# Two-layer transformer trunk with mixed-branch mixer, dense FFN and routed experts

A Trainium2 kernel in Tile, and a series of changes to it. Each change is traced through the code, then its result is given.

The kernel keeps the residual `xs` in SBUF and runs two layers, each a mixer followed by a dense FFN (layer 0) or a mixture of experts (layer 1). Weights arrive by DMA through a `Stream`, which splits each piece into `hi` and `lo` float32r parts for three-pass matmuls (`mm3`); the last `NSLIM` experts use the raw fp32 pieces instead. In `moe`, expert 0 is handled first and the others in the order `ranks` gives: `select` builds one-hot selections, `gather` collects tokens into a `Tokens` buffer, `up`, `g_T` and `down` run chunk by chunk with `down` one chunk behind, and `scatter` adds the result into `xs`. Tokens beyond an expert's capacity are handled by `overflow` inside `with tc.If(top > 0):`. Tile pools with one to a few slots per tag hold the buffers, and the framework's tracked dependencies and slot releases order the engines under `tc.manual_schedule()`.

## The inputs

The reference program's inputs, by name, type and shape:

~~~text
x: float32 [1, 256, 1024]
bias_table: float32 [32, 8]
mix_norm_g: float32 [2, 1024]
w_in: float32 [2, 1024, 6656]
conv_w: float32 [2, 3, 256]
pool_w: float32 [2, 4, 64, 64]
pool_scale: float32 [2, 256]
diff_lambda: float32 [2, 4, 32]
diff_subln_g: float32 [2, 64]
branch_proj: float32 [2, 4, 256, 1024]
w_out: float32 [2, 1024, 1024]
ffn_norm_g: float32 [2, 1024]
dense_w1: float32 [1, 1024, 2816]
dense_w3: float32 [1, 1024, 2816]
dense_w2: float32 [1, 2816, 1024]
moe_router: float32 [1, 1024, 8]
moe_w1: float32 [1, 8, 1024, 3584]
moe_w3: float32 [1, 8, 1024, 3584]
moe_w2: float32 [1, 8, 3584, 1024]
final_norm_g: float32 [1024]
~~~

## The kernel

This version passes the check below. Parts that the changes do not touch are left out, as marked.

~~~python
import math
from contextlib import ExitStack
import numpy as np
import concourse.bass as bass
import concourse.tile as tile
from concourse import mybir
F32 = mybir.dt.float32
F32R = mybir.dt.float32r
BF16 = mybir.dt.bfloat16
I32 = mybir.dt.int32
U32 = mybir.dt.uint32
AF = mybir.ActivationFunctionType
ALU = mybir.AluOpType
AX = mybir.AxisListType
PSUM = bass.MemoryType.PSUM
DRAM = bass.MemoryType.DRAM
P = 128
D = 1024
S = 256
KC = D // P
NT = S // P
DEPTH = 2
BW = 256
FF = 2816
NE = 8
FE = 3584
CHUNKS = ((0, 1024), (1024, 1024), (2048, 1024), (3072, 512))
NSLIM = 2
SLIM = 64
GROUPS = ((0,), (1, 2), (3, 4), (5,), (6,), (7,))
NBUCKET = 32
MAXDIST = 128
POOL_WINDOWS = (2, 4, 8, 16)
NEG = -1e30
RMS_EPS = 1e-6
ROOT_D = 32.0
SUBLN_EPS = 1e-5
LAM_INIT = [0.8 - 0.6 * math.exp(-0.3 * i) for i in range(DEPTH)]
EXT = 384
RAW_BUFS = 3
SPLIT_BUFS = 3
RAW2_BUFS = 5
RAW3_BUFS = 3
NRAW = RAW3_BUFS + RAW2_BUFS + 1 + RAW_BUFS
FINE = 2
C_U, C_IOTA, C_IOTA2, C_I8, C_KEY, C_CAP = 0, 128, 256, 384, 392, 400
NCONST = 408
M_J, M_CNT = 0, 128
NMIX = M_CNT + 2 * S
def cap(slot):
    return SLIM if slot >= NE - NSLIM else P
def _consts():
    c = np.zeros((P, NCONST), np.float32)
    c[:, C_U:C_U + P] = np.triu(np.ones((P, P)), 1)
    c[:, C_IOTA:C_IOTA + P] = np.arange(1, P + 1)
    c[:, C_IOTA2:C_IOTA2 + P] = np.tile(np.arange(1, SLIM + 1), P // SLIM)
# ... lines 57 to 60 left out
def _mixer_consts():
    c = np.zeros((P, NMIX), np.float32)
    c[:, M_J:M_J + P] = np.eye(P)[::-1]
    for g, w in enumerate(POOL_WINDOWS):
        cnt = np.minimum(np.arange(1, S + 1), w).astype(np.float32)
        r = (g % 2) * 64
# ... lines 67 to 79 left out
class Stream:
    def __init__(self, nc, split_pool, specs, raws, fine=(), whole=None):
        self.nc, self.sp, self.specs, self.raws, self.fine = nc, split_pool, specs, raws, fine
        self.whole = len(specs) if whole is None else whole
        self.nfree = 0
        self.made = []
        self.open = None
        self.nraw = 0
        self.nsplit = 0
        self.ntake = 0
    def load(self, n=1):
        for _ in range(n):
            if self.nraw == len(self.specs):
                return
            ap = self.specs[self.nraw]
            ap = ap() if callable(ap) else ap
            pool, tag = self.raws[self.nraw % len(self.raws)]
            a = ap.shape[1]
            t = pool.tile([P, 2048], F32, name="raw", tag=tag)
# ... lines 99 to 104 left out
    def start(self, parts):
        t, a = self.made[self.nsplit]
        hi = self.sp.tile([P, 2048], F32R, name="whi", tag="whi")
        lo = self.sp.tile([P, 2048], F32R, name="wlo", tag="wlo")
        n = 2048 // parts
        self.open = t, a, hi, lo, [slice(q * n, (q + 1) * n) for q in range(parts)]
    def high(self, q):
        t, a, hi, lo, cols = self.open
        self.nc.scalar.copy(out=hi[:, cols[q]], in_=t[:, cols[q]])
    def low(self, q, eng=None):
        t, a, hi, lo, cols = self.open
        (eng or self.nc.vector).tensor_sub(lo[:, cols[q]], t[:, cols[q]], hi[:, cols[q]])
# ... lines 117 to 122 left out
    def free(self):
        self.nfree += 1
        self.load(self.nfree + len(self.raws) - self.nraw)
# ... lines 126 to 137 left out
    def split(self):
        self.begin()
        self.finish()
    def ahead(self, n):
        while self.nsplit < min(self.ntake + n, self.whole):
            self.split()
# ... lines 144 to 152 left out
def trunk(tc, x, bias_table, mix_norm_g, w_in, conv_w, pool_w, pool_scale, diff_lambda, diff_subln_g,
# ... lines 154 to 157 left out
    with ctx:
        ctx.enter_context(tc.manual_schedule())
        cp = ctx.enter_context(tc.tile_pool(name="cp", bufs=1))
        prec = ctx.enter_context(ExitStack())
        pre = prec.enter_context(tc.tile_pool(name="pre", bufs=1, side="right"))
        dp = ctx.enter_context(tc.tile_pool(name="dp", bufs=1, space=DRAM))
        psw = ctx.enter_context(tc.tile_pool(name="psw", bufs=4, space=PSUM))
        psac = ctx.enter_context(ExitStack())
        psa = psac.enter_context(tc.tile_pool(name="psa", bufs=4, space=PSUM))
        rawp = ctx.enter_context(tc.tile_pool(name="rawp", bufs=RAW_BUFS))
        spl = ctx.enter_context(tc.tile_pool(name="spl", bufs=SPLIT_BUFS))
        np_ = ctx.enter_context(tc.tile_pool(name="np", bufs=1))
        hp = ctx.enter_context(tc.tile_pool(name="hp", bufs=1))
        sm = ctx.enter_context(tc.tile_pool(name="sm", bufs=4))
        def wk(name="wk"):
            return psw.tile([P, 512], F32, name=name, tag="wk")
        def acc(name="acc"):
            return psa.tile([P, 512], F32, name=name, tag="acc")
        mm = nc.tensor.matmul
        def mm3(o, lhs, rhs, first, last):
            mm(o, lhsT=lhs[0], rhs=rhs[0], start=first, stop=False)
            mm(o, lhsT=lhs[0], rhs=rhs[1], start=False, stop=False)
            mm(o, lhsT=lhs[1], rhs=rhs[0], start=False, stop=last)
        def copy_act(o, i):
            nc.scalar.copy(out=o, in_=i)
        xs = cp.tile([P, NT, D], F32, name="xs")
        ident = cp.tile([P, P], F32, name="ident")
# ... lines 185 to 190 left out
        def win_spec(l, c0):
            return w_in[l].rearrange("(k p) n -> p k n", p=P)[:, :, c0:c0 + 256]
# ... lines 193 to 215 left out
        cst = cp.tile([P, NCONST], F32, name="cst")
        mhalf = cp.tile([P, 8], F32, name="mhalf")
        nc.vector.memset(mhalf, -0.5)
        onesb = cp.tile([P, P], BF16, name="onesb")
        nc.vector.memset(onesb, 1.0)
        warm = cp.tile([P, 8], F32, name="warm")
        nc.scalar.activation(out=warm, in_=mhalf, func=AF.Square)
        vrow = pre.tile([32, P], F32, name="vrow")
# ... lines 224 to 226 left out
        vrow2 = pre.tile([18, P], F32, name="vrow2")
        cmx = pre.tile([P, NMIX], F32, name="cmx")
        tab = pre.tile([NBUCKET + 1, 8], F32, name="tab")
        pw = pre.tile([P, DEPTH, 2, 64], F32, name="pw")
        dl = pre.tile([P, DEPTH, 4, 32], F32, name="dl")
        rt = cp.tile([P, KC, NE], F32, name="rt")
# ... lines 233 to 249 left out
        upperb = cp.tile([P, P], BF16, name="upperb")
        upad = pre.tile([P, 2, 2 + S], F32, name="upad")
        nc.vector.memset(upad, 0.0)
        ppad = pre.tile([P, 2, 16 + S], F32, name="ppad")
        nc.vector.memset(ppad, 0.0)
        vecs = cp.tile([P, 50], F32, name="vecs")
        sg = cp.tile([P, DEPTH], F32, name="sg")
        neglam = cp.tile([P, DEPTH], F32, name="neglam")
        bias = pre.tile([P, 8, S], F32, name="bias")
        def new_ss():
            return sm.tile([P, 2], F32, name="ss", tag="ss")
        def split_pair(pool, shape, tag, bufs=None):
            return (pool.tile(shape, F32R, name=tag + "h", tag=tag + "h", bufs=bufs),
                    pool.tile(shape, F32R, name=tag + "l", tag=tag + "l", bufs=bufs))
        def keep_warm(n):
            pt = wk("kw")
            for _ in range(n):
                mm(pt[:, 0:P], lhsT=onesb, rhs=onesb, start=True, stop=True)
        def sumsq(t, n, ss):
            junk = np_.tile([P, 512], BF16, name="junk", tag="junk", bufs=1)
            nc.scalar.activation(out=junk, in_=xs[:, t, n * 512:(n + 1) * 512], func=AF.Square,
                                 accum_out=ss[:, n:n + 1])
        def rstd(ss, r=None):
            v = sm.tile([P, 1], F32, name="v", tag="v")
            nc.vector.tensor_scalar(out=v, in0=ss[:, 1:2], scalar1=ss[:, 0:1], scalar2=D * RMS_EPS, op0=ALU.add,
                                    op1=ALU.add)
            if r is None:
                r = sm.tile([P, 1], F32, name="r", tag="r")
            nc.gpsimd.tensor_tensor(out=r, in0=v, in1=mhalf[:, 0:1], op=ALU.pow)
            return r
        def norm_head(ss):
            return diag(rstd(ss))
        def diag(r):
            dg = pre.tile([P, P], F32, name="dg", tag="dg", bufs=2)
            nc.vector.tensor_scalar(out=dg, in0=ident, scalar1=r, scalar2=ROOT_D, op0=ALU.mult, op1=ALU.mult)
            return dg
# ... lines 286 to 291 left out
        def residual(t, n, pt):
            o = xs[:, t, n * 512:(n + 1) * 512]
            nc.vector.tensor_add(o, o, pt)
        class Norm:
            def __init__(self, row, tag):
                self.row = row
                self.hT = split_pair(hp, [P, KC, S], tag)
                self.ss = [new_ss() for _ in range(NT)]
                self.dg = [None] * NT
                self.h = {}
            def part(self, t, n):
                sumsq(t, n, self.ss[t])
                if n == 0:
                    return []
                self.dg[t] = norm_head(self.ss[t])
                return [(4, lambda: self.high(t, 0)), (5, lambda: self.high(t, 1)), (6, lambda: self.low(t, 0))]
            def scale(self):
                pass
            def part_of(self, t, b):
                return slice(None), slice(4 * b, 4 * b + 4), slice(t * P, (t + 1) * P)
            def high(self, t, b):
                pt = norm_rows(t, self.dg[t], b)
                g = vecs[:, self.row + 4 * b:self.row + 4 * b + 4].unsqueeze(2).to_broadcast([P, 4, P])
                h = pre.tile([P, 4, P], F32, name="h32", tag="h32", bufs=4)
# ... lines 316 to 318 left out
            def low(self, t, b):
                o = self.part_of(t, b)
                nc.vector.tensor_sub(self.hT[1][o], self.h.pop((t, b)), self.hT[0][o])
            def close(self, t, n, pt, st):
                residual(t, n, pt)
                sumsq(t, n, self.ss[t])
                self.low(0, 1)
                for q in range(1, 4):
                    st.high(q)
                r = rstd(self.ss[t])
                st.low(0)
                self.dg[t] = diag(r)
                for q in range(1, 4):
                    st.low(q)
                st.done()
# ... lines 334 to 370 left out
        def setup_bias(mx, oh):
            pe_ = wk("pe")
            mm(pe_[0:8, 0:EXT], lhsT=tab, rhs=oh, start=True, stop=True)
            ext = mx.tile([8, EXT], F32, name="ext", tag="lg", bufs=2)
            nc.vector.tensor_copy(out=ext, in_=pe_[0:8, 0:EXT])
            scr = dp.tile([8, EXT], F32, name="scr")
            nc.gpsimd.dma_start(out=scr, in_=ext)
            hk = mx.tile([P, 8, S], F32, name="hk", tag="mg")
# ... lines 379 to 381 left out
        def setup_bias2(hk):
            for q in range(4):
                pb = wk("pb")
                mm(pb, lhsT=cmx[:, M_J:M_J + P], rhs=hk[:, 2 * q:2 * q + 2, :], start=True, stop=True)
                nc.vector.tensor_copy(out=bias[:, 2 * q:2 * q + 2, :], in_=pb.rearrange("p (h s) -> p h s", h=2))
        def setup_lam(mx):
# ... lines 388 to 395 left out
            pr = mx.tile([P, DEPTH, 2, 32], F32, name="pr", tag="lg", bufs=2)
            nc.vector.tensor_mul(pr, dl[:, :, 0:4:2, :], dl[:, :, 1:4:2, :])
            sl = sm.tile([P, DEPTH, 2], F32, name="sl", tag="sl", bufs=1)
            nc.vector.tensor_reduce(out=sl, in_=pr, axis=AX.X, op=ALU.add)
            el = sm.tile([P, DEPTH, 2], F32, name="el", tag="el", bufs=1)
# ... lines 401 to 410 left out
        def rows_N(pt, w, hT, t):
            for k in range(KC):
                c = slice(t * P, (t + 1) * P)
                mm3(pt[:, t * BW:(t + 1) * BW], (hT[0][:, k, c], hT[1][:, k, c]),
                    (w[0][:, k, :], w[1][:, k, :]), k == 0, k == KC - 1)
        def mixer(l, mx, nxt, mtag, spare, idle):
            hT = nxt.hT
            if l == 0:
                oh = mx.tile([NBUCKET + 1, EXT], F32, name="oh", tag="lg", bufs=2)
                small_loads(oh)
            def proj_T(w):
                pt = wk("pj")
                rows_T(pt, w, hT)
                return pt
            u = {}
            y = [None] * 4
            def scores(q, k, os_, kk, c, h):
                maps = len(os_)
                rs = sm.tile([P, 2, 2], F32, name="rs", tag="rs")
                sx = sm.tile([P, 2, 2], F32, name="sx", tag="sx")
                nm = sm.tile([P, 2, 2], F32, name="nm", tag="nm")
# ... lines 432 to 438 left out
                for m in range(maps):
                    lg = mx.tile([P, P + S], F32, name="lg", tag="lg", bufs=2)
# ... lines 441 to 445 left out
                for m in range(maps):
                    p = mx.tile([P, P + S], F32, name="p", tag="p", bufs=3)
# ... lines 448 to 452 left out
            def transposed(p):
# ... lines 454 to 457 left out
                pT = mx.tile([P, 3 * P], F32, name="pT", tag="pT", bufs=2)
# ... lines 459 to 464 left out
                def norm():
                    nc.vector.reciprocal(rs[:, 0, :], sx[:, 0, :])
                    nc.vector.tensor_scalar_mul(p[:, 0:P], p[:, 0:P], rs[:, 0, 0:1])
                    nc.vector.tensor_scalar_mul(p[:, P:], p[:, P:], rs[:, 0, 1:2])
                return norm
            def a_T(h):
                stt["a", h] = transposed(stt["a", h])
# ... lines 472 to 495 left out
            def d_T(h):
                stt["d", h] = transposed(stt["d", h])
            def d_V(h):
                pT = stt.pop(("d", h))
                if "od" not in u:
                    u["od"] = mx.tile([P, NT, BW], F32, name="od", tag="od")
# ... lines 502 to 508 left out
            def d_N():
                od = u["od"]
                sq = mx.tile([P, 512], F32, name="sq", tag="s1")
                nc.vector.tensor_mul(sq, od.rearrange("p t c -> p (t c)"), od.rearrange("p t c -> p (t c)"))
                v8 = sm.tile([P, 8], F32, name="v8", tag="v8", bufs=1)
                nc.vector.tensor_reduce(out=v8, in_=sq.rearrange("p (a d) -> p a d", d=64), axis=AX.X, op=ALU.add)
                nc.vector.tensor_scalar(out=v8, in0=v8, scalar1=1.0 / 64, scalar2=SUBLN_EPS, op0=ALU.mult, op1=ALU.add)
                r8 = sm.tile([P, 8], F32, name="r8", tag="r8", bufs=1)
                nc.gpsimd.tensor_tensor(out=r8, in0=v8, in1=mhalf, op=ALU.pow)
                def rest():
                    on = mx.tile([P, 512], F32, name="on", tag="s2")
# ... lines 520 to 536 left out
            def pool_sums():
                W = 16 + S
                s1 = mx.tile([P, 2, W], F32, name="s1", tag="s1")
                nc.gpsimd.tensor_add(s1[:, :, 1:], ppad[:, :, 1:], ppad[:, :, :W - 1])
                s2 = mx.tile([P, 2, W], F32, name="s2", tag="s2")
                nc.gpsimd.tensor_add(s2[:, :, 3:], s1[:, :, 3:], s1[:, :, 1:W - 2])
                pl = mx.tile([P, 2, S], F32, name="pl", tag="t2", bufs=5)
# ... lines 544 to 568 left out
            def conv():
                cv = mx.tile([P, 2, S], F32, name="cv", tag="t2", bufs=5)
# ... lines 571 to 609 left out
            for name in mix_names:
                w = None if begun else st.take(0)
                after = []
                if name in ("va", "vd"):
                    pt = begun.pop(0)
                    u[name] = mx.tile([P, NT, BW], F32, name=name, tag=name)
                    copy_act(u[name].rearrange("p t c -> p (t c)"), pt)
                else:
# ... lines 618 to 632 left out
                    else:
                        u[name] = mx.tile([P, 2, S], F32, name=name, tag=name)
# ... lines 635 to 648 left out
            mg = mx.tile([P, KC, S], F32, name="mg", tag="mg")
# ... lines 650 to 657 left out
            def gate():
                w = st.take(0)
                pt = proj_T(w)
                g = mx.tile([P, 512], F32, name="tg", tag="t2", bufs=5)
                nc.scalar.activation(out=g, in_=pt, func=AF.Tanh, scale=0.5)
                return g
            def mg_at(m, j):
                return m[:, 2 * j:2 * j + 2, :].rearrange("p c s -> p (c s)")
# ... lines 666 to 684 left out
            for j in range(4):
                pt = branch(b, w, j)
                o = mx.tile([P, 512], F32, name="pj", tag="t2", bufs=5)
# ... lines 688 to 691 left out
            def merged(j):
                dst, hi, lo = mg_at(mg, j), mg_at(mT[0], j), mg_at(mT[1], j)
                nc.scalar.mul(out=hi, in_=dst, mul=0.5)
                nc.vector.scalar_tensor_tensor(out=lo, in0=dst, scalar=0.5, in1=hi.bitcast(F32),
                                               op0=ALU.mult, op1=ALU.subtract)
# ... lines 697 to 707 left out
        def out_proj(mT, nxt, early):
            def block(pt, w2, t, ks):
                c = slice(t * P, (t + 1) * P)
                for k in ks:
# ... lines 712 to 742 left out
        def dense_ffn(fp, now, nxt):
            hT = now.hT
            NU = FF // 256
            ya = [[acc("ya") for n in range(2)] for t in range(NT)]
            gT = [None] * NU
            def up(w):
                pt = wk("ab")
                rows_T(pt, w, hT)
                return pt
# ... lines 752 to 771 left out
            for i in range(NU):
                begun = now.first(st) if i == 0 else None
                pa = begun[0] if begun else up(st.take(0))
                sl = fp.tile([P, 512], F32, name="sl", tag="sl", bufs=2)
# ... lines 776 to 816 left out
        class Route:
            def __init__(self, l, mp, gb, tag):
                self.mp, self.gb = mp, gb
                self.hn = hp.tile([P, NT, D], F32, name="hn", tag=tag + "h")
                self.ss = [new_ss() for _ in range(NT)]
                one = dict(bufs=1)
                self.r = sm.tile([P, NT], F32, name="rr", tag="rr", **one)
                self.lp = sm.tile([P, NT, NE], F32, name="lp", tag="lp", **one)
                self.lg = sm.tile([P, NT, NE], F32, name="lgr", tag="lgr", **one)
                self.m8 = sm.tile([P, NT, 8], F32, name="m8", tag="m8", **one)
                self.i8 = sm.tile([P, NT, 8], U32, name="i8", tag="i8", **one)
                self.fi = sm.tile([P, NT, 2], F32, name="fi", tag="fi", **one)
                self.oh = [sm.tile([P, NT, NE], F32, name=f"oh{q}", tag=f"oh{q}", **one) for q in range(2)]
                self.mkb = sm.tile([P, NT, NE], BF16, name="mkb", tag="mkb", **one)
                self.po = sm.tile([P, NT, NE], F32, name="po", tag="po", **one)
                self.sel = None
            def scale(self):
                for n in range(2):
                    nc.scalar.mul(out=self.gb[n], in_=self.gb[n], mul=ROOT_D)
# ... lines 836 to 840 left out
            def turn(self, t, n):
# ... lines 842 to 845 left out
                xT = self.mp.tile([P, 4, P], F32, name="xT", tag="g", bufs=2)
# ... lines 847 to 873 left out
            def placed(self, t):
                nc.vector.scalar_tensor_tensor(out=self.po[:, t, :], in0=self.pp[:, 0:NE], scalar=1.0,
                                               in1=self.mkb[:, t, :], op0=ALU.add, op1=ALU.mult)
            def select(self, places, base=0, ts=range(NT)):
                if ts[0] == 0:
                    self.sel = self.mp.tile([P, NT, 2, P], F32, name="sel", tag="sel", bufs=1)
                for t in ts:
                    for q, (place, c) in enumerate(places):
                        nc.vector.tensor_scalar(out=self.sel[:, t, q, :], in0=cst[:, c:c + P],
                                                scalar1=float(base), scalar2=place(t), op0=ALU.add,
                                                op1=ALU.is_equal)
                return self.sel
            def first(self, ts):
                return self.select([(lambda t: self.po[:, t, 0:1], C_IOTA)], 0, ts)
            def part(self, t, n):
                sumsq(t, n, self.ss[t])
                if n == 0:
                    hooks = [(3, lambda: self.turn(t, 0)), (6, lambda: self.logits(t, 0))]
                    if t == NT - 1:
                        hooks.append((6, lambda: nc.vector.tensor_mul(self.hn[:, t, 0:512], xs[:, t, 0:512], self.gb[0])))
                    return hooks
                rstd(self.ss[t], self.r[:, t:t + 1])
                def settle():
                    self.choose(t)
                    self.rows(t)
                def position():
                    self.place(t, (0,))
                    self.placed(t)
                    self.first(range(t, t + 1))
                return [(1, lambda: self.turn(t, 1)), (3, lambda: self.logits(t, 1)), (4, settle), (6, position)]
            def gather(self, ga, ks, t, n=1):
                w, per = n * P, 4 // n
                for k in ks:
                    mm(ga[k // per][:, (k % per) * w:(k % per + 1) * w], lhsT=self.hn[:, t, k * P:(k + 1) * P],
                       rhs=self.sel[:, t, 0:n, :], start=t == 0 and k % per == 0,
                       stop=t == NT - 1 and k % per == per - 1)
            def close(self, t, n, pt, mst):
                f = slice(0, 512)
                self.ga = ga = [acc("ga") for _ in range(2)]
                residual(t, 1, pt)
                mst.low(0)
                mst.high(1)
                mst.low(1)
                self.gather(ga, (0, 1), 0)
                sumsq(t, 1, self.ss[t])
                self.turn(t, 1)
                rstd(self.ss[t], self.r[:, t:t + 1])
                self.gather(ga, (2, 3), 0)
                self.logits(t, 1, True)
                nc.scalar.activation(out=self.hn[:, t, f], in_=self.hn[:, t, f], func=AF.Copy, scale=self.r[:, t:t + 1])
                for q in range(2, 4):
                    mst.high(q)
                self.place(t, (0,))
                self.gather(ga, (4, 5), 0)
                self.choose(t)
                self.gather(ga, (6,), 0)
                self.place(t, (1,))
                self.gather(ga, (7,), 0)
                self.placed(t)
                self.first(range(t, t + 1))
                for q in range(2, 4):
                    mst.low(q)
                mst.done()
                mst.start(4)
                for q in range(4):
                    mst.high(q)
                    mst.low(q, nc.gpsimd)
                mst.done()
                self.gather(ga, range(KC), t)
        def moe(l, mp, raw2, xtag, mst, route, ranks):
            hn, m8, oh = route.hn, route.m8, route.oh
            def s_(name, shape, dt=F32):
                return sm.tile(shape, dt, name=name, tag=name, bufs=1)
# ... lines 947 to 950 left out
            def gates():
# ... lines 952 to 961 left out
                for t in range(NT):
                    nc.vector.tensor_scalar_mul(gt[:, t, :], oh[0][:, t, :], w0[:, t, :])
                    nc.vector.scalar_tensor_tensor(out=gt[:, t, :], in0=oh[1][:, t, :], scalar=w1[:, t, :],
                                                   in1=gt[:, t, :], op0=ALU.mult, op1=ALU.add)
                nc.scalar.activation(out=warm, in_=mhalf, func=AF.Silu)
            def rank():
                pp = misc("pc")
# ... lines 969 to 986 left out
                for src, dst in ((route.po, pos), (gt, gts)):
                    for t in range(NT):
                        of = sm.tile([P, NE, NE], F32, name="of", tag="of", bufs=2)
                        nc.vector.tensor_mul(of, who, src[:, t, :].unsqueeze(1).to_broadcast([P, NE, NE]))
                        nc.vector.tensor_reduce(out=dst[:, :, t], in_=of, axis=AX.X, op=ALU.add)
                of = sm.tile([P, NE, NE], F32, name="of", tag="of", bufs=2)
# ... lines 993 to 1001 left out
            def numbers(ei):
                for s in range(1, NE):
                    ranks[s] = nc.values_load(ei[0:1, s - 1:s], engines=[mybir.EngineType.SP], min_val=0, max_val=NE - 1,
                                              skip_runtime_bounds_check_because="an index among the eight counts")
            def place(s):
                return lambda t: pos[:, (s - 1) % NE, t:t + 1]
            def share(s, t):
                return gts[:, (s - 1) % NE, t:t + 1]
            def slim(s):
                return s >= NE - NSLIM
            def select(group):
                return route.select([(place(s), C_IOTA2 if slim(s) else C_IOTA) for s in group])
            def sel_T(sel, q):
                pt = misc("st")
                for t in range(NT):
                    nc.tensor.transpose(pt[:, t * P:(t + 1) * P], sel[:, t, q, :], ident)
                sT = mp.tile([P, NT, P], F32R, name="sT", tag="sT", bufs=4)
                copy_act(sT, pt[:, 0:S].rearrange("p (t s) -> p t s", t=2))
                return sT
            class Tokens:
                def __init__(self, group, tag):
                    self.group, self.n = group, len(group)
                    self.per = 4 // self.n
                    self.slim = slim(group[0])
                    if self.slim:
                        self.x = hp.tile([P, KC, P], F32, name="xf", tag=xtag + tag)
                    elif self.n == 1:
                        x = hp.tile([P, 2, KC, P], F32R, name="xg", tag=xtag + tag)
                        self.x = [x[:, :, 4 * z:4 * z + 4, :] for z in range(2)]
                    else:
                        self.x = [hp.tile([P, 2, 4, 2 * P], F32R, name="xg", tag=xtag + z) for z in "hl"]
                def steps(self):
                    return range(2 * self.n)
                def part(self, b, pt=None):
                    ks = range(b * self.per, (b + 1) * self.per)
                    if pt is None:
                        pt = misc("ga")
                        for t in range(NT):
                            route.gather({b: pt}, ks, t, self.n)
                    i = pt.rearrange("p (k s) -> p k s", k=self.per)
                    if self.slim:
                        copy_act(self.x[:, ks[0]:ks[0] + self.per, :], i)
                    else:
                        hi, lo = [self.x[ks[0] // 4][:, y, ks[0] % 4:ks[0] % 4 + self.per, :] for y in range(2)]
                        copy_act(hi, i)
                        nc.vector.tensor_sub(lo, i, hi)
                def at(self, s, kk):
                    if self.slim:
                        return [self.x[:, kk, h * SLIM:(h + 1) * SLIM] for h in range(2)]
                    q = self.group.index(s)
                    c = slice(q * P, (q + 1) * P)
                    return [self.x[kk // 4][:, y, kk % 4, c] for y in range(2)]
            def up(xg, s, i, look, hooks={}):
                cw = CHUNKS[i][1]
                per, ks = 4096 // cw // 2, 2048 // cw
                nt = KC // ks
                hw = cw // 2
                pts = [wk("up") for _ in range(1 if slim(s) else cw // 512)]
                for z in range(nt):
                    w = mst.take(look)
                    for k in range(ks):
                        kk = ks * z + k
                        x = xg.at(s, kk)
                        if slim(s):
                            for h in range(2):
                                mm(pts[0][h * SLIM:(h + 1) * SLIM, 0:hw], lhsT=x[h], rhs=w[:, k, h * hw:(h + 1) * hw],
                                   start=kk == 0, stop=kk == KC - 1)
                        else:
                            for n, pt in enumerate(pts):
                                f = slice(n * 512, (n + 1) * 512)
                                mm3(pt, x, (w[0][:, k, f], w[1][:, k, f]), kk == 0, kk == KC - 1)
                    if slim(s):
                        mst.free()
                    for f in hooks.get(z * 4 // nt, ()):
                        f()
                return [pt[:, 0:hw] for pt in pts] if slim(s) else pts
            def silu(pa):
                g = mp.tile([P, 512], F32, name="g", tag="g", bufs=2)
                nc.scalar.activation(out=g[:, 0:pa.shape[1]], in_=pa, func=AF.Silu)
                return g[:, 0:pa.shape[1]]
            def g_T(s, gs):
                if slim(s):
                    g = gs[0]
                    n = g.shape[1]
                    pt = misc("gt")
                    for q in range(n // P):
                        nc.tensor.transpose(pt[:, q * P:(q + 1) * P], g[:, q * P:(q + 1) * P], ident)
                    gp = mp.tile([P, 1024], F32, name="gf", tag="gTh")
                    copy_act(gp[:, 0:n], pt[:, 0:n])
                    return gp
                gp = split_pair(mp, [P, 1024], "gT")
                for n, g in enumerate(gs):
                    pt = misc("gt")
                    f = slice(n * 512, (n + 1) * 512)
                    for q in range(4):
                        nc.tensor.transpose(pt[:, q * P:(q + 1) * P], g[:, q * P:(q + 1) * P], ident)
                    copy_act(gp[0][:, f], pt)
                    nc.vector.tensor_sub(gp[1][:, f], pt, gp[0][:, f])
                return gp
            def down(yp, gp, s, i, look, hooks={}):
                half = CHUNKS[i][1] // 2 // P
                for z in range(half):
                    w = mst.take(look)
                    first, last = i == 0 and z == 0, i == len(CHUNKS) - 1 and z == half - 1
                    if slim(s):
                        for n in range(2):
                            f = slice(n * 512, (n + 1) * 512)
                            for h in range(2):
                                mm(yp[n][h * SLIM:(h + 1) * SLIM, :], lhsT=gp[:, z * P + h * SLIM:z * P + (h + 1) * SLIM],
                                   rhs=w[:, h, f], start=first, stop=last)
                        mst.free()
                    else:
                        for k in range(2):
                            c = slice((z + k * half) * P, (z + k * half + 1) * P)
                            for n in range(2):
                                f = slice(n * 512, (n + 1) * 512)
                                mm3(yp[n], (gp[0][:, c], gp[1][:, c]), (w[0][:, k, f], w[1][:, k, f]),
                                    first and k == 0, last and k == 1)
                    for f in hooks.get(z * 4 // half, ()):
                        f()
            def y_split(yp, n):
                ys = split_pair(mp, [P, 512], "ys")
                copy_act(ys[0], yp[n])
                nc.vector.tensor_sub(ys[1], yp[n], ys[0])
                return ys
            def scatter(s, ys, sT, n):
                f = slice(n * 512, (n + 1) * 512)
                for t in range(NT):
                    pt = misc("sc")
# ... lines 1131 to 1134 left out
            def overflow(s):
# ... lines 1136 to 1140 left out
                so = np_.tile([P, S], F32, name="so", tag="junk", bufs=1)
                nc.vector.tensor_copy(out=so, in_=pt[:, 0:S])
                over = spl.tile([P, 2, D], F32, name="over", tag="wlo")
                two = spl.tile([P, 4, 512], F32, name="two", tag="wlo")
                yo = over[:, 0, :]
                xo = over[:, 1, :].rearrange("p (k s) -> p k s", k=KC)
                for b in range(2):
                    pt = wk("go")
                    for t in range(NT):
                        route.gather({b: pt}, range(4 * b, 4 * b + 4), t)
                    nc.vector.tensor_copy(out=xo[:, 4 * b:4 * b + 4, :], in_=pt.rearrange("p (c s) -> p c s", c=4))
                for i in range(FE // 512):
                    ab = []
                    for w_ in (moe_w1, moe_w3):
                        pt = wk("uo")
                        for z in range(2):
                            t_ = spl.tile([P, 2048], F32, name="wo_", tag="whi")
# ... lines 1158 to 1160 left out
                            for k in range(4):
                                mm(pt, lhsT=xo[:, 4 * z + k, :], rhs=wv[:, k, :], start=z == 0 and k == 0,
                                   stop=z == 1 and k == 3)
                        ab.append(pt)
                    g, go = two[:, 0, :], two[:, 1, :]
                    nc.scalar.activation(out=g, in_=ab[0], func=AF.Silu)
                    nc.vector.tensor_mul(g, g, ab[1])
                    pt = wk("gt")
                    for q in range(4):
                        nc.tensor.transpose(pt[:, q * P:(q + 1) * P], g[:, q * P:(q + 1) * P], ident)
                    nc.vector.tensor_copy(out=go, in_=pt)
                    for z in range(2):
                        t_ = spl.tile([P, 2048], F32, name="wo_", tag="whi")
                        wv = t_.rearrange("p (a b) -> p a b", a=2)
# ... lines 1175 to 1177 left out
                        for n in range(2):
                            f = slice(n * 512, (n + 1) * 512)
                            pt = wk("yo")
                            for k in range(2):
                                q = 2 * z + k
                                mm(pt, lhsT=go[:, q * P:(q + 1) * P], rhs=wv[:, k, f], start=k == 0, stop=k == 1)
                            if i == 0 and z == 0:
                                nc.vector.tensor_copy(out=yo[:, f], in_=pt)
                            else:
                                nc.vector.tensor_add(yo[:, f], yo[:, f], pt)
                for t in range(NT):
                    for n in range(2):
                        f = slice(n * 512, (n + 1) * 512)
                        pt = wk("sc")
                        mm(pt, lhsT=so[:, t * P:(t + 1) * P], rhs=yo[:, f], start=True, stop=True)
                        o = xs[:, t, f]
                        nc.vector.scalar_tensor_tensor(out=o, in0=pt, scalar=share(s, t), in1=o,
                                                       op0=ALU.mult, op1=ALU.add)
            xg = Tokens(GROUPS[0], "h")
            for b in xg.steps():
                xg.part(b, route.ga[b])
            psac.close()
            psm = ctx.enter_context(tc.tile_pool(name="psm", bufs=2, space=PSUM, reuse_waits="tile"))
            def misc(name):
                return psm.tile([P, 512], F32, name=name, tag="mi")
# ... lines 1203 to 1207 left out
            prev = None
            last = len(CHUNKS) - 1
            def down_(prev, gp, hooks):
                nonlocal ys
                o = prev[0]
                if prev[1] == 0:
                    yps[o] = [psm.tile([P, 512], F32, name="y", tag=f"y{n}", bufs=1) for n in range(2)]
                down(yps[o], gp, o, prev[1], 2, hooks)
                if prev[1] == last:
                    ys = y_split(yps[o], 0)
            for s in range(NE):
                gi = next(q for q, group in enumerate(GROUPS) if s in group)
                group = GROUPS[gi]
                for i in range(len(CHUNKS)):
                    if s == NE - NSLIM and i == 2:
                        top = nc.values_load(ci[0:1, 0:1], min_val=0, max_val=S)
                        with tc.If(top > 0):
                            for o in range(NE):
                                overflow(o)
                    if s == NE - NSLIM and i == 0:
                        down_(prev, g_T(prev[0], prev[2]), {})
                        prev = None
                    pa = up(xg, s, i, 2)
                    if prev is not None:
                        gp = g_T(prev[0], prev[2])
                    g = [silu(p_) for p_ in pa]
                    if s == 0 and i == 0:
                        ei = rank()
                    if s == 0 and i == 2:
                        numbers(ei)
                    hooks = {}
                    if s == group[0] and i == 1:
                        for q, o in enumerate(group):
                            sT[o] = sel_T(sel, q)
                    if s > 0 and i == 1:
                        def half(o=s - 1):
                            nonlocal ys
                            scatter(o, ys, sT[o], 0)
                            ys = y_split(yps[o], 1)
                        hooks = {1: [half], 3: [lambda o=s - 1: scatter(o, ys, sT[o], 1)]}
                    pb = up(xg, s, i, 2, hooks)
                    for g_, p_ in zip(g, pb):
                        nc.vector.tensor_mul(g_, g_, p_)
                    more = s == group[-1] and s + 1 < NE
                    hooks = {}
                    if more and i == 2:
                        sel = select(GROUPS[gi + 1])
                    if more and i == 3:
                        xg = Tokens(GROUPS[gi + 1], "lh"[gi % 2])
                        steps = list(xg.steps())
                        for b in steps[:2]:
                            xg.part(b)
                        hooks = {q: [lambda b=b: xg.part(b)] for q, b in enumerate(steps[2:])}
                    if prev is not None:
                        down_(prev, gp, hooks)
                    prev = (s, i, g)
            e = NE - 1
            gp = g_T(e, prev[2])
            ss = [new_ss() for _ in range(NT)]
            yp = yps[e]
            xt = hp.tile([P, NT, D], F32, name="xt", tag=xtag + "l")
            gb = spl.tile([P, 2048], F32, name="gb", tag="whi")
            nc.sync.dma_start(out=gb[:, 0:D], in_=final_norm_g.partition_broadcast(P))
            gb = [gb[:, n * 512:(n + 1) * 512] for n in range(2)]
            nc.scalar.mul(out=gb[1], in_=gb[1], mul=ROOT_D)
            def last_down(n):
                w = mst.take(0)
                for q in range(2):
                    for h in range(2):
                        mm(yp[n][h * SLIM:(h + 1) * SLIM, :], lhsT=gp[:, q * P + h * SLIM:q * P + (h + 1) * SLIM],
                           rhs=w[:, 2 * h + q, :], start=False, stop=q == 1)
            def last_scatter(n):
                f = slice(n * 512, (n + 1) * 512)
                yf = mp.tile([P, 512], F32, name="yf", tag=("ysh", "ysl")[n])
                copy_act(yf, yp[n])
                sc = []
                for t in range(NT):
                    pt = misc("sc")
                    mm(pt, lhsT=sT[e][:, t, :].bitcast(F32), rhs=yf, start=True, stop=True)
                    sc.append(pt)
                for t in range(NT):
                    o = xs[:, t, f]
                    nc.vector.scalar_tensor_tensor(out=o, in0=sc[t], scalar=share(e, t), in1=o,
                                                   op0=ALU.mult, op1=ALU.add)
                    sumsq(t, n, ss[t])
            last_down(0)
            last_scatter(0)
            for t in range(NT):
                nc.vector.scalar_tensor_tensor(out=xt[:, t, 0:512], in0=xs[:, t, 0:512], scalar=ROOT_D, in1=gb[0],
                                               op0=ALU.mult, op1=ALU.mult)
            last_down(1)
            last_scatter(1)
            rs = [rstd(ss[t]) for t in range(NT)]
            for t in range(NT):
                nc.scalar.activation(out=xt[:, t, 0:512], in_=xt[:, t, 0:512], func=AF.Copy, scale=rs[t])
                nc.vector.scalar_tensor_tensor(out=xt[:, t, 512:1024], in0=xs[:, t, 512:1024], scalar=rs[t],
                                               in1=gb[1], op0=ALU.mult, op1=ALU.mult)
                for n in range(2):
                    f = slice(n * 512, (n + 1) * 512)
                    nc.sync.dma_start(out=out[0, t * P:(t + 1) * P, f], in_=xt[:, t, f])
        ranks = [None] * NE
        def of_expert(w_, s):
            return w_[0, bass.ds(0 if s == 0 else ranks[s], 1)]
        def moe_stream():
            def ups(w_, s, i, z):
                c0, cw = CHUNKS[i]
                a = 2048 // cw
                return lambda: of_expert(w_, s).rearrange("o (k p) n -> p (o k) n", p=P)[:, a * z:a * (z + 1), c0:c0 + cw]
            def downs(s, i, z):
                c0, cw = CHUNKS[i]
                half = cw // 2
                def ap():
                    w = of_expert(moe_w2, s)[:, c0:c0 + cw, :]
                    if s == NE - 1 and i == len(CHUNKS) - 1:
                        return w.rearrange("o (a p) n -> p (o a) n", p=P)[:, :, z * 512:(z + 1) * 512]
                    r0 = z * P
                    return w.rearrange("o (a r) n -> r (o a) n", r=half)[r0:r0 + P]
                return ap
            specs = []
            work = [(s, i) for s in range(NE) for i in range(len(CHUNKS))]
            whole = None
            for n in range(len(work) + 1):
                up_, down_ = [], []
                if n < len(work):
                    s, i = work[n]
                    for w_ in (moe_w1, moe_w3):
                        up_ += [ups(w_, s, i, z) for z in range(KC * CHUNKS[i][1] // 2048)]
                if n > 0:
                    s, i = work[n - 1]
                    down_ += [downs(s, i, z) for z in range(CHUNKS[i][1] // 2 // P)]
                if n < len(work) and work[n] == (NE - NSLIM, 0):
                    whole = len(specs) + len(down_)
                    specs += down_ + up_
                else:
                    specs += up_ + down_
            early = {k + z * NRAW for k in (3, 4) for z in range(2)}
            return Stream(nc, spl, specs, [], early | set(range(len(specs) - FINE, len(specs))), whole)
        mst = None
        def spare():
            nonlocal mst
            prec.close()
            raw3 = ctx.enter_context(tc.tile_pool(name="raw3", bufs=RAW3_BUFS, side="right", reuse_waits="tile"))
# ... lines 1350 to 1352 left out
        def nothing():
            pass
        hk = [None]
        tags = ("hA", "hB")
        for l in range(DEPTH):
            here, there = tags[l % 2], tags[1 - l % 2]
            last = l == DEPTH - 1
            with tc.tile_pool(name=f"mx{l}", bufs=1) as mx:
                mT = mixer(l, mx, nxt, there, spare if last else nothing,
                           (lambda: mst.load(min(1, RAW3_BUFS - mst.nraw))) if last else nothing)
            if l % 2 == 0:
                with tc.tile_pool(name=f"fp{l}", bufs=1) as fp:
# ... lines 1365 to 1368 left out
            else:
                with (tc.tile_pool(name="mp", bufs=1, reuse_waits="tile") as mp,
                      tc.tile_pool(name="raw2", bufs=RAW2_BUFS, reuse_waits="tile") as raw2):
                    gb = []
                    for n in range(2):
                        gb.append(mp.tile([P, 512], F32, name="gb", tag=("gTh", "gTl")[n]))
# ... lines 1375 to 1380 left out
_INS = ["x", "bias_table", "mix_norm_g", "w_in", "conv_w", "pool_w", "pool_scale", "diff_lambda", "diff_subln_g",
        "branch_proj", "w_out", "ffn_norm_g", "dense_w1", "dense_w3", "dense_w2", "moe_router", "moe_w1", "moe_w3",
        "moe_w2", "final_norm_g"]
def kernel(**inputs):
# ... lines 1385 to 1389 left out
    for name, a in named:
        arrays[f"in_{name}_dram"] = a
        args.append(nc.dram_tensor(f"in_{name}_dram", a.shape, mybir.dt.from_np(a.dtype), kind="ExternalInput").ap())
    args.append(nc.dram_tensor("out_0_dram", (1, S, D), F32, kind="ExternalOutput").ap())
# ... lines 1394 to 1398 left out
~~~

## The check

Each version is built for the chip and then run in the instruction-level simulator with its race detector on. The run must end, and the outputs must be finite and agree with the reference within bounds. A version can fail by a data race (a PSUM bank conflict among them), a semaphore race, a deadlock, NaN or inf, wrong values, a read of memory that it has not written, or a refusal by the build. The simulator fills memory that was never written with NaN and refuses most reads of bytes that still belong to an earlier tile. Tile gives a tile its slot at its first write; tiles of one tag take their slots in the order in which the code first writes them, while other ready work may be reordered; a deadlock over slots is found when the kernel is built.

## Change 1, to the kernel above

~~~diff
--- before.py
+++ after.py
@@ -1219,7 +1219,7 @@
                 gi = next(q for q, group in enumerate(GROUPS) if s in group)
                 group = GROUPS[gi]
                 for i in range(len(CHUNKS)):
-                    if s == NE - NSLIM and i == 2:
+                    if s == NE - NSLIM and i == 1:
                         top = nc.values_load(ci[0:1, 0:1], min_val=0, max_val=S)
                         with tc.If(top > 0):
                             for o in range(NE):
~~~

The change runs the guarded `overflow` pass before the second chunk of expert `NE - NSLIM` instead of before its third. Two things are to be checked: whether every tile that `overflow` takes from `spl` finds its `whi` or `wlo` slot free of unread split weights, and whether the `sel` tile that `sel_T` reads for this expert's group still holds that group's selection when it is read.

At `s` = 6, `i` = 0, `down_(prev, g_T(prev[0], prev[2]), {})` issues the matmuls of expert 5's last chunk. `moe_stream` ends `whole` with exactly those down pieces, and `ahead` splits nothing past `self.whole`. By `i` = 1 every split pair has its last reader behind it. `over` and `two` take two of three `wlo` slots and each `wo_` one of `whi`, so this place holds.

The `sel` tile of group `(6,)` is filled by `sel = select(GROUPS[gi + 1])` at `s` = 5, `i` = 2. Its last readers are the transposes of `sel_T`, under `if s == group[0] and i == 1:`, after `pa = up(xg, s, i, 2)`. The block now opens that same trip. It runs `overflow(o)` for eight experts, each gathering through `self.sel`, so each needs its own `Route.select` tile, `tag="sel", bufs=1`.

The block is one scheduling unit and needs the single slot. Group `(6,)` holds it until `sel_T` has read. Under `tc.manual_schedule()`, `sel_T` follows the block. Neither can start.

Verdict: it deadlocks.

Result: the version deadlocked.

~~~text
DeadlockException: Deadlock detected!
Tile sel_12216 (needed by I-12215, BassTileConditionalBlock from kernel.py::1224) is waiting for a slot of tag 'sel' (without tag= or offset=, a tile's tag is its name) of pool 'mp' (bufs=1); all of that tag's slots are held by sel_11850.
If the tiles on a line above must be live at the same time, raise bufs= for their tag or give some of them another tag.
  line 1394, in kernel: with tile.TileContext(nc) as tc:
~~~

## Change 2, to the kernel above

~~~diff
--- before.py
+++ after.py
@@ -27,7 +27,7 @@
 CHUNKS = ((0, 1024), (1024, 1024), (2048, 1024), (3072, 512))
 NSLIM = 2
 SLIM = 64
-GROUPS = ((0,), (1, 2), (3, 4), (5,), (6,), (7,))
+GROUPS = ((0,), (1, 2), (3, 4), (5, 6), (7,))
 NBUCKET = 32
 MAXDIST = 128
 POOL_WINDOWS = (2, 4, 8, 16)
@@ -1019,17 +1019,11 @@
                 copy_act(sT, pt[:, 0:S].rearrange("p (t s) -> p t s", t=2))
                 return sT
             class Tokens:
-                def __init__(self, group, tag):
-                    self.group, self.n = group, len(group)
+                def __init__(self, group):
+                    self.n = len(group)
+                    self.x = [hp.tile([P, 2, 4, 2 * P], F32R, name="xg", tag=xtag + z) for z in "hl"]
+                    self.group = group
                     self.per = 4 // self.n
-                    self.slim = slim(group[0])
-                    if self.slim:
-                        self.x = hp.tile([P, KC, P], F32, name="xf", tag=xtag + tag)
-                    elif self.n == 1:
-                        x = hp.tile([P, 2, KC, P], F32R, name="xg", tag=xtag + tag)
-                        self.x = [x[:, :, 4 * z:4 * z + 4, :] for z in range(2)]
-                    else:
-                        self.x = [hp.tile([P, 2, 4, 2 * P], F32R, name="xg", tag=xtag + z) for z in "hl"]
                 def steps(self):
                     return range(2 * self.n)
                 def part(self, b, pt=None):
@@ -1038,19 +1032,25 @@
                         pt = misc("ga")
                         for t in range(NT):
                             route.gather({b: pt}, ks, t, self.n)
+                    z, k = ks[0] // 4, ks[0] % 4
                     i = pt.rearrange("p (k s) -> p k s", k=self.per)
-                    if self.slim:
-                        copy_act(self.x[:, ks[0]:ks[0] + self.per, :], i)
-                    else:
-                        hi, lo = [self.x[ks[0] // 4][:, y, ks[0] % 4:ks[0] % 4 + self.per, :] for y in range(2)]
-                        copy_act(hi, i)
-                        nc.vector.tensor_sub(lo, i, hi)
+                    fat = [q for q, s in enumerate(self.group) if not slim(s)]
+                    if fat:
+                        c = slice(fat[0] * P, (fat[-1] + 1) * P)
+                        hi, lo = [self.x[z][:, y, k:k + self.per, c] for y in range(2)]
+                        copy_act(hi, i[:, :, c])
+                        nc.vector.tensor_sub(lo, i[:, :, c], hi)
+                    for q, s in enumerate(self.group):
+                        if slim(s):
+                            c = slice(q * P, (q + 1) * P)
+                            copy_act(self.x[z].bitcast(F32)[:, 0, k:k + self.per, c], i[:, :, c])
                 def at(self, s, kk):
-                    if self.slim:
-                        return [self.x[:, kk, h * SLIM:(h + 1) * SLIM] for h in range(2)]
                     q = self.group.index(s)
+                    x = self.x[kk // 4]
                     c = slice(q * P, (q + 1) * P)
-                    return [self.x[kk // 4][:, y, kk % 4, c] for y in range(2)]
+                    if slim(s):
+                        return [x.bitcast(F32)[:, 0, kk % 4, q * P + h * SLIM:q * P + (h + 1) * SLIM] for h in range(2)]
+                    return x[:, 0, kk % 4, c], x[:, 1, kk % 4, c]
             def up(xg, s, i, look, hooks={}):
                 cw = CHUNKS[i][1]
                 per, ks = 4096 // cw // 2, 2048 // cw
@@ -1086,7 +1086,7 @@
                     pt = misc("gt")
                     for q in range(n // P):
                         nc.tensor.transpose(pt[:, q * P:(q + 1) * P], g[:, q * P:(q + 1) * P], ident)
-                    gp = mp.tile([P, 1024], F32, name="gf", tag="gTh")
+                    gp = mp.tile([P, 1024], F32R, name="gTh", tag="gTh").bitcast(F32)
                     copy_act(gp[:, 0:n], pt[:, 0:n])
                     return gp
                 gp = split_pair(mp, [P, 1024], "gT")
@@ -1168,6 +1168,7 @@
                     pt = wk("gt")
                     for q in range(4):
                         nc.tensor.transpose(pt[:, q * P:(q + 1) * P], g[:, q * P:(q + 1) * P], ident)
+                    go = mp.tile([P, 512], F32, name="go", tag="g", bufs=2)
                     nc.vector.tensor_copy(out=go, in_=pt)
                     for z in range(2):
                         t_ = spl.tile([P, 2048], F32, name="wo_", tag="whi")
@@ -1193,7 +1194,7 @@
                         o = xs[:, t, f]
                         nc.vector.scalar_tensor_tensor(out=o, in0=pt, scalar=share(s, t), in1=o,
                                                        op0=ALU.mult, op1=ALU.add)
-            xg = Tokens(GROUPS[0], "h")
+            xg = Tokens(GROUPS[0])
             for b in xg.steps():
                 xg.part(b, route.ga[b])
             psac.close()
@@ -1219,7 +1220,7 @@
                 gi = next(q for q, group in enumerate(GROUPS) if s in group)
                 group = GROUPS[gi]
                 for i in range(len(CHUNKS)):
-                    if s == NE - NSLIM and i == 2:
+                    if s == NE - NSLIM and i == 1:
                         top = nc.values_load(ci[0:1, 0:1], min_val=0, max_val=S)
                         with tc.If(top > 0):
                             for o in range(NE):
@@ -1253,7 +1254,7 @@
                     if more and i == 2:
                         sel = select(GROUPS[gi + 1])
                     if more and i == 3:
-                        xg = Tokens(GROUPS[gi + 1], "lh"[gi % 2])
+                        xg = Tokens(GROUPS[gi + 1])
                         steps = list(xg.steps())
                         for b in steps[:2]:
                             xg.part(b)
@@ -1265,7 +1266,7 @@
             gp = g_T(e, prev[2])
             ss = [new_ss() for _ in range(NT)]
             yp = yps[e]
-            xt = hp.tile([P, NT, D], F32, name="xt", tag=xtag + "l")
+            xt = hp.tile([P, NT, D], F32, name="xt", tag=xtag + "h")
             gb = spl.tile([P, 2048], F32, name="gb", tag="whi")
             nc.sync.dma_start(out=gb[:, 0:D], in_=final_norm_g.partition_broadcast(P))
             gb = [gb[:, n * 512:(n + 1) * 512] for n in range(2)]
@@ -1278,7 +1279,7 @@
                            rhs=w[:, 2 * h + q, :], start=False, stop=q == 1)
             def last_scatter(n):
                 f = slice(n * 512, (n + 1) * 512)
-                yf = mp.tile([P, 512], F32, name="yf", tag=("ysh", "ysl")[n])
+                yf = mp.tile([P, 512], F32R, name="yf", tag=("ysh", "ysl")[n]).bitcast(F32)
                 copy_act(yf, yp[n])
                 sc = []
                 for t in range(NT):
~~~

The change pairs experts 5 and 6, gives every `Tokens` both buffers, runs `overflow` one chunk earlier, moves `go` to tag `g`, and retypes or retags `gp`, `yf` and `xt`. Two things are to be checked: whether each `go` can get a `g` slot while `prev` holds its tile, and whether the last reads of the paired group's `sel` precede the `select` inside `overflow`.

At `s` = 6, `i` = 0, `down_` uses up expert 5's tiles and `prev` becomes `None`. The slim `up` returns one view, so `silu` writes one tile of tag `g`, and the trip ends with `prev = (s, i, g)`. That tile is last read by the transposes of `gp = g_T(prev[0], prev[2])` at `i` = 1, after `pa = up(xg, s, i, 2)`.

The block now opens trip `i` = 1. Its body writes a `go` in each of `FE // 512` = 7 steps for 8 experts: 56 tiles that work both slots of `bufs=2`. An `If` is scheduled as one unit that can't start until as many slots of the tag are free as its body uses, so it needs two free slots and finds one. It waits for `prev`'s slot, that slot waits for `g_T`, and `g_T` is written behind the block.

Group `(5, 6)` is selected at `s` = 4, `i` = 2, gathered at `i` = 3, and both its columns are transposed by `sel_T` at `s` = 5, `i` = 1. The `sel` slot is therefore free at the block. The circle over `g` remains, and nothing can advance.

Verdict: it deadlocks.

Result: the version deadlocked.

~~~text
DeadlockException: Deadlock detected!
Tile go_12274 (needed by I-12210, BassTileConditionalBlock from kernel.py::1225) is waiting for a slot of tag 'g' of pool 'mp' (bufs=2); only 1 of that tag's slots is held (by g_12168), but this control-flow block can't start until as many are free as its body uses.
If the tiles on a line above must be live at the same time, raise bufs= for their tag or give some of them another tag.
  line 1395, in kernel: with tile.TileContext(nc) as tc:
~~~

## Change 3, to the kernel above

~~~diff
--- before.py
+++ after.py
@@ -27,7 +27,7 @@
 CHUNKS = ((0, 1024), (1024, 1024), (2048, 1024), (3072, 512))
 NSLIM = 2
 SLIM = 64
-GROUPS = ((0,), (1, 2), (3, 4), (5,), (6,), (7,))
+GROUPS = ((0,), (1, 2), (3, 4), (5, 6), (7,))
 NBUCKET = 32
 MAXDIST = 128
 POOL_WINDOWS = (2, 4, 8, 16)
@@ -1019,17 +1019,11 @@
                 copy_act(sT, pt[:, 0:S].rearrange("p (t s) -> p t s", t=2))
                 return sT
             class Tokens:
-                def __init__(self, group, tag):
-                    self.group, self.n = group, len(group)
+                def __init__(self, group):
+                    self.n = len(group)
+                    self.x = [hp.tile([P, 2, 4, 2 * P], F32R, name="xg", tag=xtag + z) for z in "hl"]
+                    self.group = group
                     self.per = 4 // self.n
-                    self.slim = slim(group[0])
-                    if self.slim:
-                        self.x = hp.tile([P, KC, P], F32, name="xf", tag=xtag + tag)
-                    elif self.n == 1:
-                        x = hp.tile([P, 2, KC, P], F32R, name="xg", tag=xtag + tag)
-                        self.x = [x[:, :, 4 * z:4 * z + 4, :] for z in range(2)]
-                    else:
-                        self.x = [hp.tile([P, 2, 4, 2 * P], F32R, name="xg", tag=xtag + z) for z in "hl"]
                 def steps(self):
                     return range(2 * self.n)
                 def part(self, b, pt=None):
@@ -1038,19 +1032,25 @@
                         pt = misc("ga")
                         for t in range(NT):
                             route.gather({b: pt}, ks, t, self.n)
+                    z, k = ks[0] // 4, ks[0] % 4
                     i = pt.rearrange("p (k s) -> p k s", k=self.per)
-                    if self.slim:
-                        copy_act(self.x[:, ks[0]:ks[0] + self.per, :], i)
-                    else:
-                        hi, lo = [self.x[ks[0] // 4][:, y, ks[0] % 4:ks[0] % 4 + self.per, :] for y in range(2)]
-                        copy_act(hi, i)
-                        nc.vector.tensor_sub(lo, i, hi)
+                    fat = [q for q, s in enumerate(self.group) if not slim(s)]
+                    if fat:
+                        c = slice(fat[0] * P, (fat[-1] + 1) * P)
+                        hi, lo = [self.x[z][:, y, k:k + self.per, c] for y in range(2)]
+                        copy_act(hi, i[:, :, c])
+                        nc.vector.tensor_sub(lo, i[:, :, c], hi)
+                    for q, s in enumerate(self.group):
+                        if slim(s):
+                            c = slice(q * P, (q + 1) * P)
+                            copy_act(self.x[z].bitcast(F32)[:, 0, k:k + self.per, c], i[:, :, c])
                 def at(self, s, kk):
-                    if self.slim:
-                        return [self.x[:, kk, h * SLIM:(h + 1) * SLIM] for h in range(2)]
                     q = self.group.index(s)
+                    x = self.x[kk // 4]
                     c = slice(q * P, (q + 1) * P)
-                    return [self.x[kk // 4][:, y, kk % 4, c] for y in range(2)]
+                    if slim(s):
+                        return [x.bitcast(F32)[:, 0, kk % 4, q * P + h * SLIM:q * P + (h + 1) * SLIM] for h in range(2)]
+                    return x[:, 0, kk % 4, c], x[:, 1, kk % 4, c]
             def up(xg, s, i, look, hooks={}):
                 cw = CHUNKS[i][1]
                 per, ks = 4096 // cw // 2, 2048 // cw
@@ -1086,7 +1086,7 @@
                     pt = misc("gt")
                     for q in range(n // P):
                         nc.tensor.transpose(pt[:, q * P:(q + 1) * P], g[:, q * P:(q + 1) * P], ident)
-                    gp = mp.tile([P, 1024], F32, name="gf", tag="gTh")
+                    gp = mp.tile([P, 1024], F32R, name="gTh", tag="gTh").bitcast(F32)
                     copy_act(gp[:, 0:n], pt[:, 0:n])
                     return gp
                 gp = split_pair(mp, [P, 1024], "gT")
@@ -1141,7 +1141,6 @@
                 so = np_.tile([P, S], F32, name="so", tag="junk", bufs=1)
                 nc.vector.tensor_copy(out=so, in_=pt[:, 0:S])
                 over = spl.tile([P, 2, D], F32, name="over", tag="wlo")
-                two = spl.tile([P, 4, 512], F32, name="two", tag="wlo")
                 yo = over[:, 0, :]
                 xo = over[:, 1, :].rearrange("p (k s) -> p k s", k=KC)
                 for b in range(2):
@@ -1162,12 +1161,12 @@
                                 mm(pt, lhsT=xo[:, 4 * z + k, :], rhs=wv[:, k, :], start=z == 0 and k == 0,
                                    stop=z == 1 and k == 3)
                         ab.append(pt)
-                    g, go = two[:, 0, :], two[:, 1, :]
-                    nc.scalar.activation(out=g, in_=ab[0], func=AF.Silu)
+                    g = silu(ab[0])
                     nc.vector.tensor_mul(g, g, ab[1])
                     pt = wk("gt")
                     for q in range(4):
                         nc.tensor.transpose(pt[:, q * P:(q + 1) * P], g[:, q * P:(q + 1) * P], ident)
+                    go = mp.tile([P, 512], F32, name="go", tag="g", bufs=2)
                     nc.vector.tensor_copy(out=go, in_=pt)
                     for z in range(2):
                         t_ = spl.tile([P, 2048], F32, name="wo_", tag="whi")
@@ -1193,7 +1192,7 @@
                         o = xs[:, t, f]
                         nc.vector.scalar_tensor_tensor(out=o, in0=pt, scalar=share(s, t), in1=o,
                                                        op0=ALU.mult, op1=ALU.add)
-            xg = Tokens(GROUPS[0], "h")
+            xg = Tokens(GROUPS[0])
             for b in xg.steps():
                 xg.part(b, route.ga[b])
             psac.close()
@@ -1219,7 +1218,7 @@
                 gi = next(q for q, group in enumerate(GROUPS) if s in group)
                 group = GROUPS[gi]
                 for i in range(len(CHUNKS)):
-                    if s == NE - NSLIM and i == 2:
+                    if s == NE - NSLIM and i == 1:
                         top = nc.values_load(ci[0:1, 0:1], min_val=0, max_val=S)
                         with tc.If(top > 0):
                             for o in range(NE):
@@ -1253,7 +1252,7 @@
                     if more and i == 2:
                         sel = select(GROUPS[gi + 1])
                     if more and i == 3:
-                        xg = Tokens(GROUPS[gi + 1], "lh"[gi % 2])
+                        xg = Tokens(GROUPS[gi + 1])
                         steps = list(xg.steps())
                         for b in steps[:2]:
                             xg.part(b)
~~~

The change pairs experts 5 and 6 in two-buffer `Tokens`, runs `overflow` one chunk earlier, and replaces `two` with `g` and `go` tiles of tag `g`. Two things are to be checked: whether the two `g` slots suffice for `silu`'s tile, `go` and the tile held in `prev`, and whether expert 6's columns of `x`, written and read through `bitcast(F32)`, keep full fp32 values.

Tag `g` of `mp` has two slots. At `s` = 6, `i` = 0, `g = [silu(p_) for p_ in pa]` writes one tile, because a slim `up` returns one view, and `prev = (s, i, g)` keeps it. Its last readers are the transposes of `g_T(prev[0], prev[2])` at `i` = 1, placed after `pa = up(xg, s, i, 2)`. The block stands at the top of that trip, before both.

Each of the body's 8 × 7 = 56 steps first takes a tile in `g = silu(ab[0])` and then one for `go`: 112 tiles over two slots. The `If` is one unit, so no release outside can feed it midway; it needs both slots and one is held. The first `silu` tile thus keeps the block waiting for `prev`'s slot, which waits for `g_T`, which follows the block under `tc.manual_schedule()`. The circle is closed.

Expert 6's columns 128 to 255 are written by `copy_act` through `bitcast(F32)` and read through the same view in `at`, beside fp32 raw weights. They keep full fp32 values, but the kernel does not get past the slots.

Verdict: it deadlocks.

Result: the version deadlocked.

~~~text
DeadlockException: Deadlock detected!
Tile g_12266 (needed by I-12210, BassTileConditionalBlock from kernel.py::1223) is waiting for a slot of tag 'g' (without tag= or offset=, a tile's tag is its name) of pool 'mp' (bufs=2); only 1 of that tag's slots is held (by g_12168), but this control-flow block can't start until as many are free as its body uses.
If the tiles on a line above must be live at the same time, raise bufs= for their tag or give some of them another tag.
  line 1393, in kernel: with tile.TileContext(nc) as tc:
~~~

## Change 4, to the kernel above

~~~diff
--- before.py
+++ after.py
@@ -1265,7 +1265,7 @@
             gp = g_T(e, prev[2])
             ss = [new_ss() for _ in range(NT)]
             yp = yps[e]
-            xt = hp.tile([P, NT, D], F32, name="xt", tag=xtag + "l")
+            xt = hp.tile([P, NT, D], F32, name="xt", tag=xtag + "h")
             gb = spl.tile([P, 2048], F32, name="gb", tag="whi")
             nc.sync.dma_start(out=gb[:, 0:D], in_=final_norm_g.partition_broadcast(P))
             gb = [gb[:, n * 512:(n + 1) * 512] for n in range(2)]
@@ -1278,7 +1278,7 @@
                            rhs=w[:, 2 * h + q, :], start=False, stop=q == 1)
             def last_scatter(n):
                 f = slice(n * 512, (n + 1) * 512)
-                yf = mp.tile([P, 512], F32, name="yf", tag=("ysh", "ysl")[n])
+                yf = mp.tile([P, 512], F32R, name="yf", tag=("ysh", "ysl")[n]).bitcast(F32)
                 copy_act(yf, yp[n])
                 sc = []
                 for t in range(NT):
~~~

The change places `xt` under tag `xtag + "h"` instead of `xtag + "l"` and allocates `yf` as `F32R`, used through a `bitcast(F32)` view. Two things are to be checked: whether the last reader of the `Tokens` tile in `xtag + "h"` comes before the first write of `xt`, and whether the matmul in `last_scatter` reads `yf` as the fp32 values that `copy_act` wrote.

`Tokens(GROUPS[gi + 1], "lh"[gi % 2])` with `gi` = 3 puts expert 6 into `xtag + "h"`, and with `gi` = 4 puts expert 7 into `xtag + "l"`. Expert 6's tile is last read by `pb = up(xg, s, i, 2, hooks)` at `s` = 6, `i` = 3, before `xg` is rebound. The first write of `xt` comes after `last_scatter(0)`, behind all of expert 7's `up` calls. `xt` needs 2 × 1024 × 4 = 8192 bytes per partition, the size that the group `(1, 2)` buffers of [P, 2, 4, 2 * P] already give the slot. It is free and large enough.

`yf` has the type and shape of the `ysh` and `ysl` tiles made by `y_split`. `copy_act(yf, yp[n])` writes through the `F32` view, so fp32 values are stored. The matmul pairs `rhs=yf` with `sT[e][:, t, :].bitcast(F32)`; both operands are `F32`, and the selection holds only 0 and 1.

Expert 6's `ys` tiles have their last reader in the hooks at `s` = 7, `i` = 1, ahead of `last_scatter`. Each `yf` therefore obtains its slot.

Verdict: it passes the check.

Result: the version passed the check.
